# A change to a kernel

A Trainium2 kernel in Tile for eight cores. Each change is traced through the code before it is run; then its result is given, and at the end why.

## The inputs

From the reference program:

~~~python
D_MODEL = 2048
BATCH = 1
SEQ = 256
DEPTH = 1
GRID_W = 64
CTX_LEN = 256
N_MIXERS = 3
CHUNK = 64
EPS = 1e-6
GATE_CLIP = 30.0
FFN_HIDDEN = -(-8 * D_MODEL // (3 * 256)) * 256
HG_DK = 128
HG_HEADS = D_MODEL // HG_DK
HG_KEY_W = HG_HEADS * HG_DK
HG_DV = D_MODEL // HG_HEADS
HG_VAL_W = HG_HEADS * HG_DV
GLA_HEADS = 4
GLA_KEY_W = D_MODEL // 2
GLA_VAL_W = D_MODEL
GLA_DK = GLA_KEY_W // GLA_HEADS
GLA_DV = GLA_VAL_W // GLA_HEADS
GLA_GATE_RANK = 16
GLA_GATE_NORM = 16.0
DN_DK = 128
DN_DV = 128
DN_QK_HEADS = D_MODEL // 128
DN_V_HEADS = 2 * DN_QK_HEADS
DN_KEY_W = DN_QK_HEADS * DN_DK
DN_VAL_W = DN_V_HEADS * DN_DV
DN_QKV_W = 2 * DN_KEY_W + DN_VAL_W
CONV_K = 5
N_HG = (DEPTH + N_MIXERS - 1) // N_MIXERS
N_GLA = (DEPTH + N_MIXERS - 2) // N_MIXERS
N_DN = DEPTH // N_MIXERS
kernel_name = "hybrid_bidir_hgrn2_gla_deltanet_dit"
~~~

The reference program's inputs, by name, type and shape, before any split over the cores:

~~~text
x: bfloat16 [1, 256, 2048]
c: bfloat16 [1, 2048]
ctx: bfloat16 [1, 256, 2048]
c_ctx: bfloat16 [2048]
w_ada: bfloat16 [1, 2048, 12288]
b_ada: bfloat16 [1, 12288]
norm_mix: bfloat16 [1, 2048]
norm_ffn: bfloat16 [1, 2048]
hg_lb_logits: bfloat16 [1, 2048]
hg_w_in: bfloat16 [1, 2048, 6144]
hg_w_f: bfloat16 [1, 2, 2048, 2048]
hg_o_norm: bfloat16 [1, 128]
hg_w_o: bfloat16 [1, 2048, 2048]
gla_w_in: bfloat16 [0, 2048, 6144]
gla_w_g1: bfloat16 [0, 2, 2048, 16]
gla_w_g2: bfloat16 [0, 2, 16, 1024]
gla_b_g: bfloat16 [0, 2, 1024]
gla_o_norm: bfloat16 [0, 512]
gla_w_o: bfloat16 [0, 2048, 2048]
dn_w_in: bfloat16 [0, 2048, 12288]
dn_conv: bfloat16 [0, 5, 8192]
dn_w_b: bfloat16 [0, 2, 2048, 32]
dn_w_a: bfloat16 [0, 2, 2048, 32]
dn_a_log: bfloat16 [0, 2, 32]
dn_dt_bias: bfloat16 [0, 2, 32]
dn_o_norm: bfloat16 [0, 128]
dn_w_o: bfloat16 [0, 4096, 2048]
ffn_w_gate: bfloat16 [1, 2048, 5632]
ffn_w_up: bfloat16 [1, 2048, 5632]
ffn_w_down: bfloat16 [1, 5632, 2048]
final_norm: bfloat16 [2048]
~~~

## The kernel

This version passes the check below.

~~~python
import numpy as np
import concourse.bass as bass
from concourse import mybir
from concourse.bass import ds
from contextlib import ExitStack
F32 = mybir.dt.float32
BF16 = mybir.dt.bfloat16
U8 = mybir.dt.uint8
ACT = mybir.ActivationFunctionType
ALU = mybir.AluOpType
ALL = ("core_a", "core_b", "hbm")
EPS = 1e-6
D = 2048
KT = 16
GROUPS = [list(range(8))]
PIECES = (256, 256, 192)
ROWB = 16
ROWF = 28
ROWO = 30
def input_shard_spec():
    return {
        "hg_w_f": (None, None, None, ALL),
        "hg_w_o": (None, None, ALL),
        "ffn_w_gate": (None, None, ALL),
        "ffn_w_up": (None, None, ALL),
        "ffn_w_down": (None, ALL, None),
    }
def _masks():
    i = np.arange(128)
    s, t = i[:, None], i[None, :]
    m = np.zeros((128, 7, 128), np.uint8)
    for l in range(7):
        m[:, l, :] = ((s >> (l + 1)) == (t >> (l + 1))) & ((s >> l) != (t >> l))
    return m
def kernel(tc, ins, outs):
    nc = tc.nc
    out = outs[0]
    pid = nc.partition_id()
    V, S, G, T, P = nc.vector, nc.scalar, nc.gpsimd, nc.tensor, nc.sync
    E = mybir.EngineType
    def col(g):
        return ds(pid * 256 + g * 2048, 256)
    masks_d = nc.inline_tensor(_masks(), name="lvl_masks")
    ident_d = nc.inline_tensor(np.eye(128, dtype=np.float32), name="ident32")
    def after(dma, op):
        tc.add_manual_dep(dma.ins, op.ins.name, mybir.DependencyInfo(mybir.DependencyClass.Sync, mybir.DependencyReason.DATA), reason="hold the load behind the exchange")
    with ExitStack() as es:
        pool = es.enter_context(tc.sbuf_pool(name="sb", bufs=1))
        ps = es.enter_context(tc.psum_pool(name="ps", bufs=1))
        def at(shape, dt, name, o):
            return pool.tile(shape, dt, name=name, tag=name, offset=o)
        def nbytes(shape, dt):
            n = mybir.dt.size(dt)
            for d in shape[1:]:
                n *= d
            return (n + 31) // 32 * 32
        class Region:
            def __init__(self, start, end):
                self.o, self.end = start, end
            def __call__(self, shape, dt, name):
                o = self.o
                self.o += nbytes(shape, dt)
                assert self.o <= self.end, (name, self.o, self.end)
                return at(shape, dt, name, o)
        def psb(shape, dt, name, tag):
            return ps.tile(shape, dt, name=name, tag=tag, bufs={"big": 4, "tp": 2, "sm": 2}[tag])
        K = 1024
        r1 = 0
        r2 = 41152
        r2end = r2 + 41 * K
        r3 = r2end
        r4 = r3 + 16 * K
        r5 = r4 + 32 * K
        r6 = r5 + 44 * K
        new = Region(r6 + 8 * K, 191 * K)
        R1 = Region(r1, r2)
        wf = [R1([128, 2, 4, 256], BF16, f"wf{i}") for i in range(4)]
        wq = R1([128, KT, 256], BF16, "wq")
        wvg = R1([128, KT, 512], BF16, "wvg")
        R2 = Region(r2, r2end)
        ada01 = [[R2([128, 8, 256], BF16, f"ada01_{g}{i}") for i in range(2)] for g in range(2)]
        r2b = R2.o
        xr = [R2([128, D], BF16, f"xr{j}") for j in range(4)]
        R3 = Region(r3, r4)
        aTc = [R3([128, 4, 256], BF16, f"aTc{i}") for i in range(4)]
        aTl = [R3([128, 4, 256], BF16, f"aTl{i}") for i in range(4)]
        R4 = Region(r4, r5)
        ada = [R4([128, KT, 256], BF16, f"ada{g}") for g in range(4)]
        junk = [at([128, D], BF16, f"junk{i}", r5 + i * 4 * K) for i in range(2)]
        wo = at([128, KT, 256], BF16, "wo", r6)
        vr1 = new([32, 128], BF16, "vr1")
        vr = new([31, 128], BF16, "vr")
        vc1 = new([128, 32], F32, "vc1")
        vc = new([128, 31], F32, "vc")
        sg2 = new([128, 32], F32, "sg2")
        s2 = new([128, KT, 2], BF16, "s2")
        ident32 = new([128, 128], F32, "ident32s")
        ident = new([128, 128], BF16, "ident")
        ones32 = new([128, 128], F32, "ones32")
        inv16 = new([128, 1], BF16, "inv16")
        lvl = new([128, 7, 128], U8, "lvl")
        scr = new([128, 1], F32, "scr")
        sjunk = new([128, 16], F32, "sjunk")
        scr2 = new([128, 1], F32, "scr2")
        mhalf = new([128, 2], F32, "mhalf")
        rows = new([128, 8], F32, "rows")
        modall = new([128, 8, 8], F32, "modall")
        modA = new([128, KT, 2], F32, "modA")
        modB = new([128, KT, 2], F32, "modB")
        ss = [new([128, 2], F32, f"ss{j}") for j in range(2)]
        ssb = [new([128, 2], F32, f"ssb{j}") for j in range(2)]
        xown = new([128, 2, 256], BF16, "xown")
        xT = new([128, 2, 256], BF16, "xT")
        fnb = new([128, 256], F32, "fnb")
        fnr = new([128, 256], BF16, "fnr")
        bcol = new([128, 8], F32, "bcol")
        A4 = new([128, 2], F32, "A4")
        dg5 = new([128, 2, 128], BF16, "dg5")
        hb = [new([128, 2, 128], BF16, f"hb{t}") for t in range(2)]
        man = es.enter_context(tc.manual_schedule(engines={E.PE, E.Activation, E.DVE, E.Pool, E.SP}))
        vc_ctx = ins["ctx"][0].rearrange("(j p) d -> j p d", p=128)
        xl = ins["x"][0].rearrange("(j p) d -> j p d", p=128)
        S.dma_start(out=vr1[0:16, :], in_=ins["c"][0, :].rearrange("(k p) -> k p", p=128))
        S.dma_start(out=vr1[16:32, :], in_=ins["c_ctx"][:].rearrange("(k p) -> k p", p=128))
        S.dma_start(out=ident32[:], in_=ident_d[:, :])
        V.memset(scr[:], 1.0)
        S.activation(scr[:], scr[:], ACT.Sigmoid)
        for j in range(2):
            P.dma_start(out=xr[j][:], in_=vc_ctx[j])
        P.dma_start(out=vr[0:16, :], in_=ins["norm_mix"][0, :].rearrange("(k p) -> k p", p=128))
        P.dma_start(out=vr[ROWO:ROWO + 1, :], in_=ins["hg_o_norm"][0:1, :])
        wa = ins["w_ada"][0].rearrange("(k p) c -> p k c", p=128)
        for g in range(2):
            for i in range(2):
                P.dma_start(out=ada01[g][i][:], in_=wa[:, 8 * i:8 * i + 8, col(g)])
        def load_wf(i):
            return [P.dma_start(out=wf[i][:, d], in_=ins["hg_w_f"][0, d, 512 * i:512 * i + 512, :].rearrange("(k p) c -> p k c", p=128)) for d in range(2)]
        G.memset(scr2[:], 1.0)
        G.memset(mhalf[:], -0.5)
        G.tensor_tensor(scr2[:], scr2[:], mhalf[:, 0:1], ALU.pow)
        for t in range(2):
            G.dma_start(out=vr[ROWB + 6 * t:ROWB + 6 * t + 6, :], in_=ins["b_ada"][0].rearrange("(g r) -> g r", g=6)[:, ds(pid * 256 + t * 128, 128)])
        G.dma_start(out=vr[ROWF:ROWF + 2, :], in_=ins["norm_ffn"][0, col(0)].rearrange("(t p) -> t p", p=128))
        V.memset(ones32[:], 1.0)
        V.memset(inv16[:], 1.0 / D)
        def rsqrt(t):
            G.tensor_tensor(t, t, mhalf[0:t.shape[0], 0:t.shape[1]], ALU.pow)
        def sum8(dst, src, root=True):
            n, w = dst.shape[0], 8 * (src.shape[2] if len(src.shape) == 3 else 1)
            o_, j_ = ones32[0:n, 0:w], sjunk[0:n, 0:w]
            if len(src.shape) == 3:
                o_, j_ = (a.rearrange("p (r c) -> p r c", r=8) for a in (o_, j_))
            V.tensor_tensor_reduce(j_, src, o_, 1.0, EPS, ALU.mult, ALU.add, dst)
            if root:
                rsqrt(dst)
        def columns(dst, src, n):
            p_ = psb([128, n], BF16, "pcol", "tp")
            T.transpose(p_[:], src[:], ident[0:n, 0:n])
            V.tensor_copy(dst[:], p_[:])
        def norm(i):
            def scale(j):
                for hf in range(2):
                    x_ = xr[2 * i + j][:, hf * 1024:hf * 1024 + 1024]
                    op = V.tensor_scalar(x_, x_, ss[i][:, j:j + 1], None, ALU.mult)
                return op
            for j in range(2):
                xa, xb = xr[2 * i + j][:, 0:1024], xr[2 * i + j][:, 1024:2048]
                sj, bj = ss[i][:, j:j + 1], ssb[i][:, j:j + 1]
                V.tensor_tensor_reduce(junk[1][:, 0:1024], xa, xa, 1.0 / D, EPS, ALU.mult, ALU.add, sj)
                S.activation(junk[0][:, 0:1024], xb, ACT.Square, scale=D ** -0.5, accum_out=bj)
                if i == 0 and j == 0:
                    V.tensor_copy(ident[:], ident32[:])
                if i == 0 and j == 1:
                    columns(vc1, vr1, 32)
                    S.activation(sg2[:], vc1[:], ACT.Sigmoid)
                V.tensor_tensor(sj, sj, bj, ALU.add)
                rsqrt(sj)
                if j == 1:
                    scale(0)
                    if i == 0:
                        V.tensor_tensor(s2[:].rearrange("p k w -> p w k"), vc1[:].rearrange("p (w k) -> p w k", w=2), sg2[:].rearrange("p (w k) -> p w k", w=2), ALU.mult)
            return scale(1)
        def transposes(i, j0, pt):
            for kk in range(4):
                k = 4 * i + kk
                for j in range(2):
                    T.transpose(pt[:, kk, j * 128:(j + 1) * 128], xr[j0 + j][:, k * 128:(k + 1) * 128], ident[:])
        def ctx_tile(i):
            pt = psb([128, 4, 256], BF16, "pt", "tp" if i < 2 else "big")
            transposes(i, 0, pt)
            if i % 2 == 0:
                V.tensor_copy(aTc[i][:], pt[:])
            else:
                S.copy(aTc[i][:], pt[:])
        warm = at([128, 512], BF16, "warm", r5 + 16 * K)
        V.memset(warm[:], 0.0)
        def warm_up(n):
            pw = psb([128, 512], F32, "pw", "big")
            for i in range(n):
                T.matmul(pw[:], lhsT=warm[:, 0:128], rhs=warm[:], start=True, stop=True)
        warm_up(12)
        last = norm(0)
        after(load_wf(0)[0], last)
        prc = [psb([128, 2, 2], F32, f"prc{ct}", "sm") for ct in range(2)]
        def prow(g, halves=(0, 1)):
            for i in halves:
                for ct in range(2):
                    for k in range(8 * i, 8 * i + 8):
                        T.matmul(prc[ct][:, g, :], lhsT=ada01[g][i][:, k % 8, ct * 128:(ct + 1) * 128], rhs=s2[:, k, :], start=(k == 0), stop=(k == KT - 1))
        bias = vc[:, ROWB:ROWB + 12].rearrange("p (t g) -> p g t", g=6)
        warm_up(7)
        prow(0, (0,))
        prow(0, (1,))
        warm_up(1)
        ctx_tile(0)
        columns(vc, vr, 31)
        warm_up(1)
        prow(1, (0,))
        ctx_tile(1)
        warm_up(1)
        prow(1, (1,))
        rv = rows[:].rearrange("p (g t w) -> p g t w", g=2, t=2)
        for ct in range(2):
            last = V.tensor_tensor(rv[:, :, ct], prc[ct][:], bias[:, 0:2, ct].unsqueeze(2).to_broadcast([128, 2, 2]), ALU.add)
        ctx_tile(2)
        ctx_tile(3)
        warm_up(2)
        with tc.collective(replica_groups=GROUPS, shared_outs=[modall[:]], sems=1) as cc:
            (recv,) = cc.sems
            n = cc.remote_dma_broadcast_einops(modall[:], rows[:], remote_sem=recv, repeat="R p f -> S p R f")
            cc.wait_inc(recv, n, acquire=[modall[:]])
        after(load_wf(1)[1], last)
        load_wf(2)
        for j in range(2):
            P.dma_start(out=xr[2 + j][:], in_=xl[j])
        load_wf(3)
        wi = ins["hg_w_in"][0].rearrange("(k p) c -> p k c", p=128)
        P.dma_start(out=wq[:], in_=wi[:, :, col(0)])
        P.dma_start(out=wvg[:, :, 0:256], in_=wi[:, :, col(1)])
        P.dma_start(out=wvg[:, :, 256:512], in_=wi[:, :, col(2)])
        P.dma_start(out=xown[:], in_=ins["x"][0].rearrange("(j p) d -> p j d", p=128)[:, :, col(0)])
        P.dma_start(out=lvl[:], in_=masks_d[:, :, :])
        P.dma_start(out=fnr[:], in_=ins["final_norm"][col(0)].unsqueeze(0).to_broadcast([128, 256]))
        for j in range(3):
            P.dma_start(out=ada[j][:], in_=wa[:, :, col(2 + j)])
        P.dma_start(out=wo[:], in_=ins["hg_w_o"][0].rearrange("(k p) c -> p k c", p=128))
        P.dma_start(out=ada[3][:], in_=wa[:, :, col(5)])
        mv = modall[:].rearrange("p r (g t w) -> p r g t w", g=2, t=2)
        mA = modA[:].rearrange("p (r t) w -> p r t w", t=2)
        nmv = vc[:, 0:16].rearrange("p (r t) -> p r t", t=2).unsqueeze(3).to_broadcast([128, 8, 2, 2])
        V.tensor_copy(modB[:].rearrange("p (r t) w -> p r t w", t=2), mv[:, :, 0])
        V.scalar_tensor_tensor(mA, mv[:, :, 1], 1.0, nmv, ALU.add, ALU.mult)
        def modulate(dst, src, k, w, dve):
            a, b = modA[:, k, w:w + 1], modB[:, k, w:w + 1]
            if dve:
                V.tensor_scalar(dst, src, a, b, ALU.mult, ALU.add)
            else:
                S.activation(dst, src, ACT.Identity, bias=b, scale=a)
        B = Region(r2, r2end)
        f = B([128, 4, 512], F32, "f")
        kk_ = B([128, 4, 256], BF16, "k")
        zt = B([128, 2, 256], F32, "zt")
        gx = B([128, 4, 256], F32, "gx")
        assert B.o <= r2b
        pz = [psb([128, 512], F32, f"pz{i}", "big") for i in range(4)]
        def zmm(k, hd, lat):
            hh, d = hd // 2, hd % 2
            a = (aTl if lat else aTc)[k // 4][:, k % 4, :]
            T.matmul(pz[hd][:, lat * 256:lat * 256 + 256], lhsT=wf[k // 4][:, d, k % 4, hh * 128:(hh + 1) * 128], rhs=a, start=(k == 0), stop=(k == KT - 1))
        for k in range(KT):
            a = aTc[k // 4][:, k % 4, :]
            modulate(a, a, k, 1, k % 4 != 3)
            if k < 12:
                for hd in range(4):
                    zmm(k, hd, 0)
        for hd in (0, 2, 1, 3):
            for k in range(12, KT):
                zmm(k, hd, 0)
        norm(1)
        for hd in (0, 2, 1, 3):
            S.copy(f[:, hd, 0:256], pz[hd][:, 0:256])
        def lat_tile(i):
            for hf, tag in enumerate(("tp", "sm")):
                pt = psb([128, 2, 256], BF16, "ptl", tag)
                for kk in range(2):
                    k = 4 * i + 2 * hf + kk
                    for j in range(2):
                        T.transpose(pt[:, kk, j * 128:(j + 1) * 128], xr[2 + j][:, k * 128:(k + 1) * 128], ident[:])
                for kk in range(2):
                    modulate(aTl[i][:, 2 * hf + kk, :], pt[:, kk, :], 4 * i + 2 * hf + kk, 0, hf == 0)
        def zl(i, hh):
            for k in range(4 * i, 4 * i + 4):
                for d in range(2):
                    zmm(k, hh * 2 + d, 1)
        def gates(hh, lat):
            if lat:
                fl = f[:, 2 * hh:2 * hh + 2, 256:512]
                for d in range(2):
                    V.tensor_scalar(zt[:, d, :], pz[2 * hh + d][:, 256:512], 30.0, -30.0, ALU.min, ALU.max)
                for d in range(2):
                    S.activation(fl[:, d, :], zt[:, d, :], ACT.Sigmoid)
                S.activation(Y[hh][:, 0, :], zt[:, 0, :], ACT.Sigmoid, scale=-1.0)
                S.activation(X[hh][:, 1, :], zt[:, 1, :], ACT.Sigmoid, scale=-1.0)
            else:
                z = f[:, 2 * hh:2 * hh + 2, 0:256]
                V.tensor_scalar(z, z, 30.0, -30.0, ALU.min, ALU.max)
                S.activation(kk_[:, 2 * hh:2 * hh + 2, :], z, ACT.Sigmoid, scale=-1.0)
                S.activation(z, z, ACT.Sigmoid)
        lat_tile(0)
        lat_tile(1)
        zl(0, 0)
        lat_tile(2)
        gates(0, 0)
        zl(1, 0)
        lat_tile(3)
        zl(2, 0)
        zl(3, 0)
        B = Region(r2b, r2end)
        qs = B([128, 2, 256], F32, "qs")
        q = B([128, 2, 256], BF16, "q")
        vt = B([128, 4, 256], BF16, "vt")
        gs = B([128, 2, 256], F32, "gs")
        kg = B([128, 4, 256], BF16, "kg")
        kgT = at([128, 4, 2, 128], BF16, "kgT", r2b - 4 * K)
        st = B([128, 4, 128], BF16, "st")
        zer = B([128, 1], F32, "zer")
        X = [B([128, 2, 256], BF16, f"X{h}") for h in range(2)]
        Y = [B([128, 2, 256], BF16, f"Y{h}") for h in range(2)]
        ks = [B([128, 256], BF16, f"ks{h}") for h in range(2)]
        Ad = [B([128, 2, 128], BF16, f"Ad{h}") for h in range(2)]
        Ao = [B([128, 2, 128], BF16, f"Ao{h}") for h in range(2)]
        tots = [[B([128, 2, 256 >> l], F32, f"tot{h}{l}") for l in range(1, 8)] for h in range(2)]
        ss4 = B([128, 2, 2], F32, "ss4")
        sqo = B([128, 128], BF16, "sqo")
        og = [B([128, 2, 128], BF16, f"og{j}") for j in range(2)]
        oT = [B([128, 256], BF16, f"oT{j}") for j in range(2)]
        V.memset(zer[:], 0.0)
        def decay(hd):
            if hd % 2 == 0:
                V.memset(gx[:, hd, 255:256], 1.0)
                V.tensor_tensor_scan(gx[:, hd, 0:255][:, ::-1], f[:, hd, 1:256][:, ::-1], zer[:].to_broadcast([128, 255]), 1.0, ALU.mult, ALU.add)
            else:
                V.memset(gx[:, hd, 0:1], 1.0)
                V.tensor_tensor_scan(gx[:, hd, 1:256], f[:, hd, 0:255], zer[:].to_broadcast([128, 255]), 1.0, ALU.mult, ALU.add)
            G.tensor_tensor(kg[:, hd, :], gx[:, hd, :], kk_[:, hd, :], ALU.mult)
        gates(1, 0)
        decay(0)
        decay(1)
        gates(0, 1)
        decay(2)
        decay(3)
        def tot(h, l):
            if l == 0:
                return f[:, 2 * h:2 * h + 2, 256:512]
            return tots[h][l - 1][:]
        def total(h, l):
            tl = tot(h, l - 1).rearrange("p a (b w) -> p a b w", w=2)
            V.tensor_tensor(tot(h, l), tl[:, :, :, 0], tl[:, :, :, 1], ALU.mult)
        pq = {}
        def qmm(hh, k0, k1):
            if k0 == 0:
                pq[hh] = psb([128, 256], F32, "pq", "sm")
            for k in range(k0, k1):
                T.matmul(pq[hh][:], lhsT=wq[:, k, hh * 128:(hh + 1) * 128], rhs=aTl[k // 4][:, k % 4, :], start=(k == 0), stop=(k == KT - 1))
            if k1 == KT:
                S.activation(qs[:, hh, :], pq[hh][:], ACT.Sigmoid)
                V.scalar_tensor_tensor(q[:, hh, :], pq[hh][:], 128.0 ** -0.5, qs[:, hh, :], ALU.mult, ALU.mult)
        qmm(0, 0, KT)
        def tree_init(h):
            fl = f[:, 2 * h:2 * h + 2, 256:512]
            V.tensor_tensor(X[h][:, 0, :], q[:, h, :], fl[:, 0, :], ALU.mult)
            V.tensor_tensor(Y[h][:, 1, :], q[:, h, :], fl[:, 1, :], ALU.mult)
            V.tensor_tensor(ks[h][:], Y[h][:, 0, :], X[h][:, 1, :], ALU.add)
        def tree_diag(h):
            pd = psb([128, 2, 128], F32, "pl", "tp")
            for j in range(2):
                sl = slice(j * 128, (j + 1) * 128)
                T.matmul(pd[:, j, :], lhsT=ks[h][:, sl], rhs=q[:, h, sl], start=True, stop=True)
            S.copy(Ad[h][:], pd[:])
        def tree_level(h, l):
            H = 1 << l
            nb = 128 // H
            pl = psb([128, 2, 128], F32, "pl", "tp")
            if l < 7:
                for j in range(2):
                    sl = slice(j * 128, (j + 1) * 128)
                    dst = pl[:, j, :].rearrange("p (b w u) -> p b w u", w=2, u=H)
                    rF = X[h][:, 0, sl].rearrange("p (b w u) -> p b w u", w=2, u=H)
                    rB = Y[h][:, 1, sl].rearrange("p (b w u) -> p b w u", w=2, u=H)
                    T.matmul(dst[:, :, 1, :], lhsT=Y[h][:, 0, sl], rhs=rF[:, :, 1, :], start=True, stop=True)
                    T.matmul(dst[:, :, 0, :], lhsT=X[h][:, 1, sl], rhs=rB[:, :, 0, :], start=True, stop=True)
            else:
                T.matmul(pl[:, 0, :], lhsT=Y[h][:, 0, 0:128], rhs=X[h][:, 0, 128:256], start=True, stop=True)
                T.matmul(pl[:, 1, :], lhsT=X[h][:, 1, 128:256], rhs=Y[h][:, 1, 0:128], start=True, stop=True)
            tl = tot(h, l).rearrange("p a (b w) -> p a b w", w=2)
            xv = X[h][:].rearrange("p a (b w u) -> p a b w u", w=2, u=H)[:, :, :, 1, :]
            yv = Y[h][:].rearrange("p a (b w u) -> p a b w u", w=2, u=H)[:, :, :, 0, :]
            G.tensor_tensor(xv, xv, tl[:, :, :, 0:1].to_broadcast([128, 2, nb, H]), ALU.mult)
            V.tensor_tensor(yv, yv, tl[:, :, :, 1:2].to_broadcast([128, 2, nb, H]), ALU.mult)
            if l < 7:
                total(h, l + 1)
            if l < 7:
                V.copy_predicated(Ad[h][:], lvl[:, l:l + 1, :].to_broadcast([128, 2, 128]), pl[:])
            else:
                S.copy(Ao[h][:], pl[:])
        def states_t():
            pk = psb([128, 4, 2, 128], BF16, "pk", "big")
            for hd in range(4):
                for j in range(2):
                    T.transpose(pk[:, hd, j, :], kg[:, hd, j * 128:(j + 1) * 128], ident[:])
            S.copy(kgT[:], pk[:])
        def states():
            pst = psb([128, 4, 128], F32, "pst", "sm")
            for hd in range(4):
                hh = hd // 2
                for j in range(2):
                    T.matmul(pst[:, hd, :], lhsT=kgT[:, hd, j, :], rhs=vt[:, j, hh * 128:(hh + 1) * 128], start=(j == 0), stop=(j == 1))
            S.copy(st[:], pst[:])
        po = {}
        def o_raw(h):
            e = slice(h * 128, (h + 1) * 128)
            p_ = po[h] = psb([128, 2, 128], F32, f"po{h}", "sm")
            for j in range(2):
                sl = slice(j * 128, (j + 1) * 128)
                T.matmul(p_[:, j, :], lhsT=X[h][:, 0, sl], rhs=st[:, 2 * h, :], start=True, stop=False)
                T.matmul(p_[:, j, :], lhsT=Y[h][:, 1, sl], rhs=st[:, 2 * h + 1, :], start=False, stop=False)
                T.matmul(p_[:, j, :], lhsT=Ad[h][:, j, :], rhs=vt[:, 2 + j, e], start=False, stop=False)
                T.matmul(p_[:, j, :], lhsT=Ao[h][:, 1 - j, :], rhs=vt[:, 3 - j, e], start=False, stop=True)
            for j in range(2):
                S.activation(sqo[:], p_[:, j, :], ACT.Square, scale=128.0 ** -0.5, accum_out=ss4[:, j, h:h + 1])
                if h == 1:
                    V.tensor_scalar(ss4[:, j, :], ss4[:, j, :], EPS, None, ALU.add)
                    rsqrt(ss4[:, j, :])
        def o_gate(j):
            for h in range(2):
                V.scalar_tensor_tensor(og[j][:, h, :], po[h][:, j, :], ss4[:, j, h:h + 1], gs[:, j, h * 128:(h + 1) * 128], ALU.mult, ALU.mult)
        def o_out_head(j, h):
            pot = psb([128, 128], BF16, "pot", "tp")
            T.transpose(pot[:], og[j][:, h, :], ident[:])
            S.activation(oT[j][:, h * 128:(h + 1) * 128], pot[:], ACT.Copy, scale=vc[:, ROWO:ROWO + 1])
        tree_init(0)
        stream = [(0.53, lambda k=k: qmm(1, k, k + 4)) for k in range(0, KT, 4)]
        stream += [(0.53, lambda k=k: [zmm(kk, 2 + d, 1) for kk in (k, k + 1) for d in range(2)]) for k in range(0, KT, 2)]
        stream.append((0, lambda: head1_start()))
        def vmm(p_, a, j, cs, k0, k1):
            for k in range(k0, k1):
                T.matmul(p_, lhsT=a[k // 4][:, k % 4, j * 128:(j + 1) * 128], rhs=wvg[:, k, cs], start=(k == 0), stop=(k == KT - 1))
        def projection(a, jj, cs, tag, done):
            hold = {}
            def piece(k0):
                if k0 == 0:
                    hold["p"] = psb([128, 256], F32, "pv", tag)
                vmm(hold["p"][:], a, jj, cs, k0, k0 + 4)
                if k0 == 12:
                    done(hold["p"])
            for k0 in range(0, KT, 4):
                stream.append((0.53, lambda k0=k0: piece(k0)))
        for j in range(2):
            projection(aTc, j, slice(0, 256), "sm", lambda p_, j=j: S.copy(vt[:, j, :], p_[:]))
        def g_done(p_, j):
            S.activation(gs[:, j, :], p_[:], ACT.Silu)
        for j in range(2):
            projection(aTl, j, slice(0, 256), "big", lambda p_, j=j: S.copy(vt[:, 2 + j, :], p_[:]))
        stream.insert(len(stream) - 7, (0.5, lambda: states()))
        projection(aTl, 0, slice(256, 512), "big", lambda p_: g_done(p_, 0))
        stream.insert(len(stream) - 3, (0, lambda: head_done(0)))
        pbc = {}
        def bcmm(g, ct):
            if (g, ct) == (0, 0):
                pbc[0] = pbc[1] = pbc[2] = psb([128, 8], F32, "pbc", "big")
            if (g, ct) == (3, 0):
                pbc[3] = psb([128, 8], F32, "pb5", "sm")
            i = g * 2 + ct
            for k in range(KT):
                T.matmul(pbc[g][:, i:i + 1], lhsT=ada[g][:, k, ct * 128:(ct + 1) * 128], rhs=s2[:, k, 0:1], start=(k == 0), stop=(k == KT - 1))
            if (g, ct) == (2, 1):
                V.tensor_tensor(bcol[:, 0:6].rearrange("p (g t) -> p g t", t=2), pbc[0][:, 0:6].rearrange("p (g t) -> p g t", t=2), bias[:, 2:5], ALU.add)
                V.scalar_tensor_tensor(A4[:], bcol[:, 4:6], 1.0, vc[:, ROWF:ROWF + 2], ALU.add, ALU.mult)
        def own_transposes():
            pxt = psb([128, 2, 256], BF16, "pxt", "big")
            for ct in range(2):
                for j in range(2):
                    T.transpose(pxt[:, ct, j * 128:(j + 1) * 128], xown[:, j, ct * 128:(ct + 1) * 128], ident[:])
            S.copy(xT[:], pxt[:])
        events = [(1.6, 0, lambda: tree_diag(0), 0.13)]
        for l in range(8):
            events.append((2.25 + 1.25 * l + (0.4 if l > 5 else 0), 0, lambda l=l: tree_level(0, l), 0.13))
        events.append((14.2, 2, own_transposes, 0.3))
        for i, e_ in enumerate((9.4, 10.9, 15.0, 16.5)):
            events.append((e_, 2, lambda i=i: bcmm(i // 2, i % 2), 0.4))
        events.sort(key=lambda e: e[0])
        clock = [0.0]
        def head1_start():
            gates(1, 1)
            S.activation(scr[:], scr[:], ACT.Silu)
            b = clock[0]
            events.extend([(b + 1.0, 1, lambda: tree_init(1), 0), (b + 3.5, 0, states_t, 0.5), (b + 2.8, 1, lambda: tree_diag(1), 0.13)])
            for l in range(8):
                events.append((b + 3.1 + 1.2 * l, 1, lambda l=l: tree_level(1, l), 0.13))
            clock.append(b + 3.1 + 1.2 * 8)
            events.sort(key=lambda e: e[0])
        def pop():
            e = events.pop(0)
            e[2]()
            clock[0] += e[3]
        def head_done(h):
            while any(e[1] == h for e in events):
                pop()
            if h == 0:
                o_raw(0)
                events.append((clock[1], 1, lambda: o_raw(1), 0.5))
                events.sort(key=lambda e: e[0])
        def run():
            for dur, fn in stream:
                while events and events[0][0] <= clock[0]:
                    pop()
                fn()
                clock[0] += dur
            stream.clear()
        run()
        head_done(1)
        projection(aTl, 1, slice(256, 512), "big", lambda p_: g_done(p_, 1))
        gup = [[at([128, KT, w], BF16, f"gu{i}{u}", r5 + 32 * sum(PIECES[:i]) * 2 + u * 32 * w)[:] for u in range(2)] for i, w in enumerate(PIECES[:2])]
        gu2 = at([128, KT, 2 * PIECES[2]], BF16, "gu2", r5 + 32 * 1024)
        gup.append([gu2[:, :, 0:128], gu2[:, :, 256:384]])
        def load_gu(i, us=(0, 1)):
            c0 = sum(PIECES[:i])
            r = []
            for u in us:
                n = ("ffn_w_gate", "ffn_w_up")[u]
                src = ins[n][0].rearrange("(k p) c -> p k c", p=128)[:, :, c0:c0 + PIECES[i]]
                if i == 2:
                    if u == 0:
                        r.append(P.dma_start(out=gu2[:, :, 0:192], in_=src))
                    else:
                        r.append(P.dma_start(out=gu2[:, :, 192:256], in_=src[:, :, 128:192]))
                        r.append(P.dma_start(out=gu2[:, :, 256:384], in_=src[:, :, 0:128]))
                    continue
                for hf in range(2):
                    r.append(P.dma_start(out=gup[i][u][:, 8 * hf:8 * hf + 8], in_=src[:, 8 * hf:8 * hf + 8]))
            return r
        wd = [at([128, 6, 512], BF16, f"wd{c}", 16576 + c * 6144) for c in range(4)]
        def load_wd(c):
            sl = slice(c * 512, c * 512 + 512)
            return [P.dma_start(out=wd[c][:, 0:5, :], in_=ins["ffn_w_down"][0, 0:640, sl].rearrange("(k p) c -> p k c", p=128)),
                    P.dma_start(out=wd[c][0:64, 5, :], in_=ins["ffn_w_down"][0, 640:704, sl])]
        load_gu(0)
        load_gu(1, (0,))
        oall = [at([128, 8, 128], BF16, f"oall{i}", r1 + 2 * i * K) for i in range(4)]
        hallf = [at([128, 8, w], F32, f"hall{i}", r1 + 8 * K + o) for i, (w, o) in enumerate(((65, 0), (66, 2080), (131, 4192)))]
        hall = [t_[:].bitcast(BF16) for t_ in hallf]
        B = Region(r2, r2 + 16 * K)
        payf = [B([128, w], F32, f"pay{i}") for i, w in enumerate((65, 66, 131))]
        sqh = [B([128, 2, 128], BF16, f"sqh{t}") for t in range(2)]
        with tc.collective(replica_groups=GROUPS, shared_outs=[t_[:] for t_ in oall + hallf], sems=7) as cc:
            sems = list(cc.sems)
            def keep_warm(n):
                pw = psb([128, 512], F32, "pw", "tp")
                for i in range(n):
                    T.matmul(pw[:], lhsT=ident[:], rhs=xT[:].rearrange("p c t -> p (c t)"), start=True, stop=True)
            def cast_o(i, src):
                n = cc.remote_dma_broadcast_einops(oall[i][:], src, remote_sem=sems[i], repeat="R p f -> S p R f")
                cc.wait_inc(sems[i], n, acquire=[oall[i][:]])
            def send_o(j):
                for h in range(2):
                    o_out_head(j, h)
                    cast_o(2 * j + h, oT[j][:, h * 128:(h + 1) * 128])
            o_gate(0)
            late = stream[2:]
            del stream[2:]
            run()
            send_o(0)
            stream.extend(late)
            run()
            o_gate(1)
            while events:
                pop()
            bcmm(2, 0)
            bcmm(2, 1)
            for t_ in payf:
                V.memset(t_[:], 0.0)
            payb = [t_[:].bitcast(BF16) for t_ in payf]
            pay = [[payb[0], payb[1]], [payb[2], payb[2][:, 130:260]]]
            for ct in range(2):
                V.tensor_copy(pay[0][ct][:, 128:129], bcol[:, 2 + ct:3 + ct])
            py = [[psb([128, 128], F32, f"py{t}{ct}", "big") for ct in range(2)] for t in range(2)]
            def ymm(t, ct, i0=0, i1=KT):
                for n in range(i0, i1):
                    i = 2 * (n % 8) + n // 8
                    T.matmul(py[t][ct][:], lhsT=wo[:, i, ct * 128:(ct + 1) * 128], rhs=oall[2 * t + i % 2][:, i // 2, :], start=(n == 0), stop=(n == KT - 1))
            def h_chain(t, ct):
                V.scalar_tensor_tensor(hb[t][:, ct, :], py[t][ct][:], bcol[:, ct:ct + 1], xT[:, ct, t * 128:(t + 1) * 128], ALU.mult, ALU.add)
                S.activation(sqh[t][:, ct, :], hb[t][:, ct, :], ACT.Square)
                V.tensor_scalar(pay[t][ct][:, 0:128], hb[t][:, ct, :], A4[:, ct:ct + 1], None, ALU.mult)
            def h_sumsq(t, dst):
                pss = psb([128, 1], F32, "pss", "sm")
                for ct in range(2):
                    T.matmul(pss[:], lhsT=sqh[t][:, ct, :], rhs=inv16[:], start=(ct == 0), stop=(ct == 1))
                return V.tensor_copy(dst, pss[:])
            def h_send(i):
                n = cc.remote_dma_broadcast_einops(hallf[i][:], payf[i][:], remote_sem=sems[4 + i], repeat="R p f -> S p R f")
                cc.wait_inc(sems[4 + i], n, acquire=[hallf[i][:]])
            ymm(0, 0, 0, 8)
            send_o(1)
            ymm(0, 1, 0, 8)
            ymm(0, 0, 8, KT)
            h_chain(0, 0)
            h_send(0)
            ymm(0, 1, 8, KT)
            h_chain(0, 1)
            bcmm(3, 0)
            bcmm(3, 1)
            h_sumsq(0, payf[1][:, 65:66])
            h_send(1)
            ymm(1, 0)
            h_chain(1, 0)
            ymm(1, 1)
            h_chain(1, 1)
            sst = [B([128, 1], F32, f"sst{t}") for t in range(2)]
            dg = B([128, 2, 128], F32, "dg")
            R = B([128, 2, 128], F32, "R")
            def scale_row(t):
                sum8(sst[t][:], hallf[1 + t][:, :, 65 + 65 * t])
                V.tensor_scalar(dg[:, t, :], ident32[:], sst[t][:], None, ALU.mult)
            def scale_row2(t):
                pR = psb([128, 128], F32, "pR", "sm")
                T.matmul(pR[:], lhsT=ones32[:], rhs=dg[:, t, :], start=True, stop=True)
                S.copy(R[:, t, :], pR[:])
            F = Region(r2b, r2end)
            act = F([128, 6, 256], BF16, "act")
            gr = [F([128, 2, 128], F32, f"gr{i}") for i in range(2)]
            ur = [F([128, 2, 128], F32, f"ur{i}") for i in range(2)]
            sg = [F([128, 2, 128], F32, f"sg{i}") for i in range(2)]
            bb = [F([128, 2], F32, f"bb{i}") for i in range(2)]
            pgu = {}
            def gumm(m, u, t, cts=(0, 1)):
                if t == 0 and cts[0] == 0:
                    pgu[m, u, 0] = pgu[m, u, 1] = psb([128, 2, 130], F32, f"pgu{u}", "big")
                if m == 4 and t == 1:
                    pgu[m, u, 1] = psb([128, 2, 130], F32, f"pgu{u}", "tp")
                n = 129 if t == 0 else 128
                for k in [2 * r + ct for ct in cts for r in range(8)]:
                    a = hall[k % 2][:, k // 2, 0:n] if t == 0 else hall[2][:, k // 2, (k % 2) * 130:(k % 2) * 130 + n]
                    w = gu2[:, k, 128:256] if m == 5 else gup[m // 2][u][:, k, (m % 2) * 128:(m % 2) * 128 + 128]
                    T.matmul(pgu[m, u, t][:, t, 0:n], lhsT=w, rhs=a, start=(k == 0), stop=(k == KT - 1))
            def gupost(m, ts=(0, 1)):
                M = 128 if m < 5 else 64
                b = m % 2
                t0, t1 = ts[0], ts[-1] + 1
                g_, u_ = (pgu[m, 0, t0][0:M], pgu[m, 1, t0][0:M]) if m < 5 else (pgu[m, 0, 0][0:64], pgu[m, 0, 0][64:128])
                if t0 == 0:
                    V.tensor_copy(bb[b][0:M, 0:1], g_[:, 0, 128:129])
                    V.tensor_copy(bb[b][0:M, 1:2], u_[:, 0, 128:129])
                g__, u__, s__ = gr[b][0:M, t0:t1], ur[b][0:M, t0:t1], sg[b][0:M, t0:t1]
                V.tensor_tensor(g__, g_[:, t0:t1, 0:128], R[0:M, t0:t1], ALU.mult)
                S.activation(s__, g__, ACT.Silu, bias=bb[b][0:M, 0:1])
                V.tensor_tensor(u__, u_[:, t0:t1, 0:128], R[0:M, t0:t1], ALU.mult)
                V.scalar_tensor_tensor(act[0:M, m, t0 * 128:t1 * 128].rearrange("p (t x) -> p t x", x=128), u__, bb[b][0:M, 1:2], s__, ALU.add, ALU.mult)
            for m in range(2):
                for u in range(2):
                    gumm(m, u, 0, (0,))
                if m == 0:
                    last = h_sumsq(1, payf[2][:, 130:131])
                    h_send(2)
            scale_row(0)
            for m in range(2):
                for u in range(2):
                    gumm(m, u, 0, (1,))
            scale_row(1)
        for q_ in load_gu(1, (1,)) + load_gu(2):
            after(q_, last)
        scale_row2(0)
        gumm(0, 0, 1)
        gumm(0, 1, 1)
        scale_row2(1)
        for c in range(4):
            G.memset(wd[c][64:128, 5, :], 0.0)
            load_wd(c)
        gupost(0)
        gumm(1, 0, 1)
        gumm(1, 1, 1)
        gupost(1)
        V.tensor_tensor(bcol[:, 6:8], pbc[3][:, 6:8], bias[:, 5], ALU.add)
        for ct in range(2):
            V.tensor_scalar(dg5[:, ct, :], ident32[:], bcol[:, 6 + ct:7 + ct], None, ALU.mult)
        V.memset(act[64:128, 5, :], 0.0)
        V.tensor_copy(fnb[:], fnr[:])
        for m in (2, 3, 5):
            for u in range(1 if m == 5 else 2):
                gumm(m, u, 0)
                gumm(m, u, 1)
            gupost(m)
        for t in range(2):
            gumm(4, 0, t)
            gumm(4, 1, t)
            gupost(4, (t,))
        TP = ((0, 128), (128, 80), (208, 48))
        got = [at([128, 8, 2 * n], BF16, f"got{i}", r3 + int(o * K)) for i, ((_, n), o) in enumerate(zip(TP, (0, 4, 6.5)))]
        fallf = [at([n, 8, 130], F32, f"fall{i}", o) for i, ((_, n), o) in enumerate(zip(TP, (r3 + 8 * K, r4, r4 + 5 * K)))]
        fall = [t_[:].bitcast(BF16) for t_ in fallf]
        res = [at([n, 8, 256], BF16, f"res{i}", r4 + (10 + 4 * i) * K) for i, (_, n) in enumerate(TP)]
        finf = [F([n, 130], F32, f"fin{i}") for i, (_, n) in enumerate(TP)]
        sf = [F([n, 1], F32, f"sf{i}") for i, (_, n) in enumerate(TP)]
        part = [F([128, 8, 2, n], BF16, f"part{i}") for i, (_, n) in enumerate(TP)]
        junk2 = F([128, 256], BF16, "junk2")
        sum0 = F([128, 128], BF16, "sum0")
        for t_ in finf:
            V.memset(t_[:], 0.0)
        MS = (0, 1, 2, 3, 5, 4)
        def dmm(p_, t, c, i, m):
            o, n = TP[t]
            T.matmul(p_, lhsT=wd[c][:, m, i * 128:(i + 1) * 128], rhs=act[:, m, o:o + n], start=(m == MS[0]), stop=(m == MS[-1]))
        def down(t, c):
            n = TP[t][1]
            if (t, c) == (2, 3):
                for hf in range(2):
                    pdn = psb([128, 2, n], F32, "pdn", "big")
                    for i in range(2):
                        for m in MS:
                            dmm(pdn[:, i, :], t, c, 2 * hf + i, m)
                    (V.tensor_copy if hf == 0 else S.copy)(part[t][:, 2 * c + hf], pdn[:])
                return
            pdn = psb([128, 4, n], F32, "pdn", "big")
            for i in range(4):
                for m in MS:
                    dmm(pdn[:, i, :], t, c, i, m)
            o_ = part[t][:, 2 * c:2 * c + 2].rearrange("p s i x -> p (s i) x")
            (S.copy if c % 2 == 0 else V.tensor_copy)(o_, pdn[:])
        with tc.collective(replica_groups=GROUPS, shared_outs=[t_[:] for t_ in got + fallf], sems=6) as cc:
            sems = list(cc.sems)
            def reduce_send(t):
                n = cc.remote_dma_broadcast_einops(got[t][:], part[t][:].rearrange("p s i x -> p s (i x)"), remote_sem=sems[t], rearrange="R p S f -> S p R f")
                cc.wait_inc(sems[t], n, acquire=[got[t][:]])
            def reduce_sum(t):
                o, n = TP[t]
                pr = [psb([n, 128], F32, f"pr{ct}", "sm" if t != 1 else "tp") for ct in range(2)]
                for ct in range(2):
                    T.matmul(pr[ct][:], lhsT=hb[o // 128][:, ct, o % 128:o % 128 + n], rhs=ident[:], start=True, stop=False)
                for ct in ((1, 0) if t == 0 else (0, 1)):
                    sl = slice(ct * n, (ct + 1) * n)
                    parts = [sum0[:]] if (t, ct) == (0, 0) else [got[t][:, r, sl] for r in range(8)]
                    for a in parts:
                        T.matmul(pr[ct][:], lhsT=a, rhs=dg5[:, ct, :], start=False, stop=(a is parts[-1]))
                fb = finf[t][:].bitcast(BF16)
                for ct in ((1, 0) if t == 0 else (0, 1)):
                    sl = slice(ct * 128, ct * 128 + 128)
                    S.activation(junk2[0:n, sl], pr[ct][:], ACT.Square, scale=D ** -0.5, accum_out=finf[t][:, 128 + ct:129 + ct])
                    op = V.tensor_tensor(fb[:, sl], pr[ct][:], fnb[0:n, sl], ALU.mult)
                n_ = cc.remote_dma_broadcast_einops(fallf[t][:], finf[t][:], remote_sem=sems[3 + t], repeat="R p f -> S p R f")
                cc.wait_inc(sems[3 + t], n_, acquire=[fallf[t][:]])
                return op
            def final_scale(t):
                sum8(sf[t][:], fallf[t][:, :, 128:130], False)
                S.activation(sf[t][:], sf[t][:], ACT.Sqrt)
                V.reciprocal(sf[t][:], sf[t][:])
            def final_mul(t, c=6):
                V.tensor_scalar(res[t][:, 0:c], fall[t][:, 0:c, 0:256], sf[t][:], None, ALU.mult)
                S.activation(res[t][:, c:8], fall[t][:, c:8, 0:256], ACT.Copy, scale=sf[t][:])
            def store(t, a, b, eng):
                o, n = TP[t]
                return eng.dma_start(out=out[0, o:o + n, a * 256:b * 256], in_=res[t][:, a:b].rearrange("p r c -> p (r c)"))
            for c in range(4):
                down(0, c)
            reduce_send(0)
            S.activation(scr[:], ones32[:, 0:1], ACT.Sqrt)
            for c in range(4):
                if c == 3:
                    with nc.allow_low_precision("the sum is rounded once, like the partials"):
                        V.tensor_reduce(sum0[:], got[0][:, :, 0:128].rearrange("p r f -> p f r"), mybir.AxisListType.X, ALU.add)
                down(1, c)
            reduce_send(1)
            reduce_sum(0)
            for c in range(4):
                down(2, c)
            reduce_send(2)
            final_scale(0)
            reduce_sum(1)
            final_mul(0)
            last = reduce_sum(2)
            after(store(0, 0, 8, P), last)
            final_scale(1)
            final_mul(1)
            store(1, 0, 8, P)
            final_scale(2)
            final_mul(2)
            store(2, 0, 6, P)
            store(2, 6, 8, S)
~~~

## The check

Each version is built for the chip and then run in the instruction-level simulator with its race detector on. The run must end, and the outputs must be finite and agree with the reference within bounds. A version can fail by a data race, a semaphore race, a deadlock, NaN or inf, wrong values, a read of memory that it has not written, or a refusal by the build. The simulator fills memory that was never written with NaN and refuses most reads of bytes that still belong to an earlier tile. Tile gives a tile its slot at its first write; tiles of one tag take their slots in the order in which the code first writes them, while other ready work may be reordered; a deadlock over slots is found when the kernel is built.

## Change 1, to the kernel above

~~~diff
--- before.py
+++ after.py
@@ -98,6 +98,7 @@
         ident = new([128, 128], BF16, "ident")
         ones32 = new([128, 128], F32, "ones32")
         inv16 = new([128, 1], BF16, "inv16")
+        ones16 = new([128, 128], BF16, "ones16")
         lvl = new([128, 7, 128], U8, "lvl")
         scr = new([128, 1], F32, "scr")
         sjunk = new([128, 16], F32, "sjunk")
@@ -143,6 +144,7 @@
         G.dma_start(out=vr[ROWF:ROWF + 2, :], in_=ins["norm_ffn"][0, col(0)].rearrange("(t p) -> t p", p=128))
         V.memset(ones32[:], 1.0)
         V.memset(inv16[:], 1.0 / D)
+        V.memset(ones16[:], 1.0)
         def rsqrt(t):
             G.tensor_tensor(t, t, mhalf[0:t.shape[0], 0:t.shape[1]], ALU.pow)
         def sum8(dst, src, root=True):
@@ -484,7 +486,7 @@
             S.copy(xT[:], pxt[:])
         events = [(1.6, 0, lambda: tree_diag(0), 0.13)]
         for l in range(8):
-            events.append((2.25 + 1.25 * l + (0.4 if l > 5 else 0), 0, lambda l=l: tree_level(0, l), 0.13))
+            events.append((2.25 + 1.25 * l + (0.3 if l > 6 else 0), 0, lambda l=l: tree_level(0, l), 0.13))
         events.append((14.2, 2, own_transposes, 0.3))
         for i, e_ in enumerate((9.4, 10.9, 15.0, 16.5)):
             events.append((e_, 2, lambda i=i: bcmm(i // 2, i % 2), 0.4))
@@ -494,10 +496,10 @@
             gates(1, 1)
             S.activation(scr[:], scr[:], ACT.Silu)
             b = clock[0]
-            events.extend([(b + 1.0, 1, lambda: tree_init(1), 0), (b + 3.5, 0, states_t, 0.5), (b + 2.8, 1, lambda: tree_diag(1), 0.13)])
+            events.extend([(b + 1.6, 1, lambda: tree_init(1), 0), (b + 3.5, 0, states_t, 0.5), (b + 3.3, 1, lambda: tree_diag(1), 0.13)])
             for l in range(8):
-                events.append((b + 3.1 + 1.2 * l, 1, lambda l=l: tree_level(1, l), 0.13))
-            clock.append(b + 3.1 + 1.2 * 8)
+                events.append((b + 3.8 + 1.2 * l, 1, lambda l=l: tree_level(1, l), 0.13))
+            clock.append(b + 3.8 + 1.2 * 8)
             events.sort(key=lambda e: e[0])
         def pop():
             e = events.pop(0)
@@ -617,14 +619,16 @@
             ymm(1, 1)
             h_chain(1, 1)
             sst = [B([128, 1], F32, f"sst{t}") for t in range(2)]
-            dg = B([128, 2, 128], F32, "dg")
+            dg = B([128, 2, 2, 128], BF16, "dg")
             R = B([128, 2, 128], F32, "R")
             def scale_row(t):
                 sum8(sst[t][:], hallf[1 + t][:, :, 65 + 65 * t])
-                V.tensor_scalar(dg[:, t, :], ident32[:], sst[t][:], None, ALU.mult)
+                V.tensor_scalar(dg[:, t, 0], ident32[:], sst[t][:], None, ALU.mult)
+            V.scalar_tensor_tensor(dg[:, t, 1], ident32[:], sst[t][:], dg[:, t, 0], ALU.mult, ALU.subtract)
             def scale_row2(t):
                 pR = psb([128, 128], F32, "pR", "sm")
-                T.matmul(pR[:], lhsT=ones32[:], rhs=dg[:, t, :], start=True, stop=True)
+                for i in range(2):
+                    T.matmul(pR[:], lhsT=ones16[:], rhs=dg[:, t, i], start=(i == 0), stop=(i == 1))
                 S.copy(R[:, t, :], pR[:])
             F = Region(r2b, r2end)
             act = F([128, 6, 256], BF16, "act")
@@ -731,18 +735,22 @@
             def reduce_send(t):
                 n = cc.remote_dma_broadcast_einops(got[t][:], part[t][:].rearrange("p s i x -> p s (i x)"), remote_sem=sems[t], rearrange="R p S f -> S p R f")
                 cc.wait_inc(sems[t], n, acquire=[got[t][:]])
+            def vector_sum(t):
+                n = TP[t][1]
+                with nc.allow_low_precision("the sum is rounded once, like the partials"):
+                    V.tensor_reduce(sum0[:, 0:n], got[t][:, :, 0:n].rearrange("p r f -> p f r"), mybir.AxisListType.X, ALU.add)
             def reduce_sum(t):
                 o, n = TP[t]
                 pr = [psb([n, 128], F32, f"pr{ct}", "sm" if t != 1 else "tp") for ct in range(2)]
                 for ct in range(2):
                     T.matmul(pr[ct][:], lhsT=hb[o // 128][:, ct, o % 128:o % 128 + n], rhs=ident[:], start=True, stop=False)
-                for ct in ((1, 0) if t == 0 else (0, 1)):
+                for ct in ((1, 0) if t != 1 else (0, 1)):
                     sl = slice(ct * n, (ct + 1) * n)
-                    parts = [sum0[:]] if (t, ct) == (0, 0) else [got[t][:, r, sl] for r in range(8)]
+                    parts = [sum0[:, 0:n]] if t != 1 and ct == 0 else [got[t][:, r, sl] for r in range(8)]
                     for a in parts:
                         T.matmul(pr[ct][:], lhsT=a, rhs=dg5[:, ct, :], start=False, stop=(a is parts[-1]))
                 fb = finf[t][:].bitcast(BF16)
-                for ct in ((1, 0) if t == 0 else (0, 1)):
+                for ct in ((1, 0) if t != 1 else (0, 1)):
                     sl = slice(ct * 128, ct * 128 + 128)
                     S.activation(junk2[0:n, sl], pr[ct][:], ACT.Square, scale=D ** -0.5, accum_out=finf[t][:, 128 + ct:129 + ct])
                     op = V.tensor_tensor(fb[:, sl], pr[ct][:], fnb[0:n, sl], ALU.mult)
@@ -765,8 +773,7 @@
             S.activation(scr[:], ones32[:, 0:1], ACT.Sqrt)
             for c in range(4):
                 if c == 3:
-                    with nc.allow_low_precision("the sum is rounded once, like the partials"):
-                        V.tensor_reduce(sum0[:], got[0][:, :, 0:128].rearrange("p r f -> p f r"), mybir.AxisListType.X, ALU.add)
+                    vector_sum(0)
                 down(1, c)
             reduce_send(1)
             reduce_sum(0)
@@ -775,8 +782,9 @@
             reduce_send(2)
             final_scale(0)
             reduce_sum(1)
+            vector_sum(2)
+            last = reduce_sum(2)
             final_mul(0)
-            last = reduce_sum(2)
             after(store(0, 0, 8, P), last)
             final_scale(1)
             final_mul(1)
~~~

### Trace

1. The hunks, in order.
 - `ones16` is a new [128,128] BF16 tile in region `new`.
 - `V.memset(ones16[:], 1.0)` is added beside the `inv16` memset.
 - The times of head 0's `tree_level` events change: the extra becomes 0.3 for l=7 only.
 - In `head1_start`, `tree_init(1)`, `tree_diag(1)`, the head 1 levels and the appended clock move later.
 - `dg` changes from [128,2,128] F32 to [128,2,2,128] BF16. `scale_row` writes `dg[:, t, 0]`, a new `V.scalar_tensor_tensor` writes `dg[:, t, 1]`, and `scale_row2` runs two BF16 matmuls into `pR` (tag "sm").
 - `vector_sum(t)` is new, and `reduce_sum` uses `sum0[:, 0:n]` for t=0 and t=2.
 - The `tensor_reduce` inside the `down(1, c)` loop becomes `vector_sum(0)`.
 - At the tail, `vector_sum(2)` and `reduce_sum(2)` come before `final_mul(0)`.

2. Does `ones16` fit? r2end = 41152+41984 = 83136, r4 = 99520, r5 = 132288, r6 = 177344, so `new` starts at 185536 and ends at 195584, which leaves 10048 bytes. The running sum is vr1, vr 512; vc1, vc, sg2 896; s2 960; ident32 1472; ident 1728; ones32 2240; inv16 2272; ones16 2528; lvl 3424; scr, sjunk, scr2, mhalf, rows 3616; modall 3872; modA, modB 4128; ss, ssb 4256; xown, xT, fnb 7328; fnr 7840; bcol, A4 7904; dg5 8416; hb 9440. It fits with 608 bytes over. The memset writes the whole of `ones16` long before `scale_row2`.

3. Do the head 0 events keep their order? Level 6 is now at 2.25+7.5 = 9.75 and level 7 at 2.25+8.75+0.3 = 11.3; levels 0 to 5 are unchanged. The times still rise with l, so each level scales X and Y only after the previous level's matmuls. `head_done(0)` pops while any tag 0 event is left, before `o_raw(0)`.

4. Does head 1 keep its order? With b the clock, `tree_init(1)` is at b+1.6, `tree_diag(1)` at b+3.3, `states_t` at b+3.5, level 0 at b+3.8 and level 7 at b+12.2. `o_raw(1)` takes `clock[1]` = b+13.4, after level 7. `tree_init(1)` reads `q[:, 1]`, written by the last `qmm(1, 12, 16)`, and the sigmoids of `gates(1, 1)`; both are issued earlier. `states()` is inserted seven entries before the end of the sixteen projection pieces, so nine pieces precede it: 9·0.53 = 4.77 past b, later than b+3.5. `kgT` is therefore written first.

5. Size and operands of `dg`: 2·2·128·2 = 1024 bytes, equal to the old 2·128·4, so `R` keeps its offset. Both matmul operands are BF16 and the output is one FP32 bank. The start and stop flags of the pair are (True, False), (False, True), so one group accumulates a high part and a residual. The intended residual is `ident32*sst - dg[:, t, 0]`, and the subtraction has the right sign.

6. To which function does the residual line belong? The printed lines are:
 `def scale_row(t):`
 `    sum8(sst[t][:], ...)`
 `    V.tensor_scalar(dg[:, t, 0], ...)`
 `V.scalar_tensor_tensor(dg[:, t, 1], ident32[:], sst[t][:], dg[:, t, 0], ...)`.
 The added line is indented like `def scale_row`, not like its body. It is a statement of `kernel` inside the `with tc.collective` block, and it runs once, between the definitions of `scale_row` and `scale_row2`.

7. Which `t` does it use, or does Python stop on an unbound name? `kernel` itself ran `for t in range(2):` over the `G.dma_start(out=vr[ROWB + 6 * t...` loads, which leaves t = 1. The later uses of `t` up to this point are function parameters, comprehensions with their own scope, or the different name `t_`. So t is 1 and the statement emits an instruction: write `dg[:, 1, 1]`, read `sst[1]` and `dg[:, 1, 0]`.

8. Who has written `sst[1]` and `dg[:, 1, 0]` by then? `sst` and `dg` are created in the two lines above. The first writer of `sst[1]` is `sum8` in `scale_row(1)`, called after the gumm loops further down. The first writer of `dg[:, 1, 0]` is the `tensor_scalar` in that same call. The vector engine's stream is under `manual_schedule` with DVE in its set, and the read is traced ahead of both writers, so no dependency can put it after them.

9. What do those bytes hold? Region B restarts at r2: `payf` takes 288+288+544 = 1120 bytes and `sqh` 1024, so `sst[0]` is at r2+2144, `sst[1]` at r2+2176 and `dg` at r2+2208 to r2+3232. These bytes belonged to `ada01_00` and then to `f` ([128,4,512] F32, 8192 bytes from r2). `sst[1]` has never been written under its own name when it is read, so the read meets another tile's bytes, or a tile with no slot. The stated rule is that most such reads are refused.

10. What follows downstream? `dg[:, 0, 1]` has no writer at all: the stray line writes only index 1. `scale_row2(0)` then does `T.matmul(..., rhs=dg[:, 0, 1], ...)` on unwritten bytes. This is a second read of the same kind, and it is certain too. Even if both were let through, R would be wrong for both token halves.

11. The tail. `vector_sum(2)` writes `sum0[:, 0:48]` after `reduce_sum(0)` has read `sum0`, and it reads `got[2][:, :, 0:48]`, acquired by the wait in `reduce_send(2)`. In `reduce_sum(2)`, ct=1 goes first and ct=0 uses `sum0[:, 0:48]`, whose shape matches n = 48. `allow_low_precision` wraps the reduction. The `pr` tiles of t=2 take the two "sm" slots after those of t=0 have been read. `last` is now set before `final_mul(0)`, and `after(store(0, 0, 8, P), last)` still follows it. Nothing fails here.

12. Weighing. The space sum, the event times and the tail close. The dedented residual line reads `sst[1]` and `dg[:, 1, 0]` before any write, on every schedule and every core. It comes before the matmul on the never-written `dg[:, 0, 1]`. The old bytes were data of `f`, so a NaN is less likely to be the first sign than a refusal of the read. The forecast is a read of memory not written under that tile, met at the stray `scalar_tensor_tensor`.

Verdict before the run: it reads memory that it has not written, or goes out of bounds (chance of passing: 2 in 100).

### Result

The version read memory that it had not written, or went out of bounds.

~~~text
concourse.bass_interp.WorkerFailure: Worker process crashed during simulation: 1 (exit code 1), 2 (exit code 1), 3 (exit code 1), 4 (exit code 1), 5 (exit code 1), 6 (exit code 1), 7 (exit code 1), 8 (exit code 1)
Worker 1 raised RuntimeError: Attempt to read data for sbuf tensor dg_1306 (id: 134) accessed memory that's potentially conflicting with
- f_382 (line 51, id: 69)
(The other workers' errors are in this exception's `raised`, and on stderr.)
~~~

## Trying a fix

Steps 6 to 9 found it. The dedented residual line runs with t = 1 before `scale_row(1)`. The message's `dg_1306` is the operand `dg[:, 1, 0]`; `f_382` is the earlier owner of those bytes. Indenting the line puts it after its producers, for both t.

~~~diff
--- before.py
+++ after.py
@@ -625,5 +625,5 @@
                 sum8(sst[t][:], hallf[1 + t][:, :, 65 + 65 * t])
                 V.tensor_scalar(dg[:, t, 0], ident32[:], sst[t][:], None, ALU.mult)
-            V.scalar_tensor_tensor(dg[:, t, 1], ident32[:], sst[t][:], dg[:, t, 0], ALU.mult, ALU.subtract)
+                V.scalar_tensor_tensor(dg[:, t, 1], ident32[:], sst[t][:], dg[:, t, 0], ALU.mult, ALU.subtract)
             def scale_row2(t):
                 pR = psb([128, 128], F32, "pR", "sm")
~~~

Each `scale_row(t)` now writes `sst[t]`, the high part and the residual in that order, before `scale_row2(t)` reads both halves, so the stray read and the unwritten `dg[:, 0, 1]` disappear together. No space is added. The residual leaves a relative error near 2^-17. The reordered tail never ran in full and could hide a second fault, but steps 3, 4 and 11 hold. Chance of passing: 91 in 100.

The patched version passed the check.

The run confirms that the one indent closes the refused read and lets the moved events and the tail pass in the simulator; it was not run on a chip. It cures the fault and gives up nothing of the change. "The message's `dg_1306` is the operand `dg[:, 1, 0]`" is likely, not printed: the message names no instruction, and the matmul on the unwritten `dg[:, 0, 1]` also reads `dg`.

## Why change 1 failed

The rule comes from the statement of the check: most reads of bytes that still belong to an earlier tile are refused. Before the change, every write and read of `dg` stood inside `scale_row` or `scale_row2`, and the calls ran in that order for each t.

A chip would be harmed (not run): the code alone shows `R` would sum stale bytes into the row scale, so the outputs would be wrong.

The trace in hindsight. Steps 6 to 8 decided it: the indentation, t = 1, and the writers only in `scale_row(1)`. The recount of the sizes (10048 bytes against 9440), event times (9.75, 11.3, b+12.2, b+13.4, 4.77) and offsets (1120, 2144, 2176, 2208, 3232) agrees. The result settles that a read of `dg` was refused; the trace had put `sst[1]` under the same rule, and the message does not name it. The second fault, `dg[:, 0, 1]` without a writer, is absent from the patched version, where `scale_row(0)` writes it. The pass also supports the trace's closing of the space, event and tail steps in the simulator. No step rested on left-out lines.

To carry over. When a change adds a statement after a nested function's body, check its indentation: at the outer level it runs once at definition time, with whatever loop variable is left over, and may read tiles that only the function writes.
